# Two-layer transformer trunk with three attention mixers, gated merge and final normalisation

A Trainium2 kernel in Tile, and a series of changes to it. Each change is traced through the code, then its result is given.

Each layer normalises and modulates x into split high and low parts `uh` and `ul`, projects them on PE, runs three attention mixers (c, b, a), merges their gated outputs and adds the result to x. `Weave` turns Python generators into one list of items: `first_phase`, `v_phase` and `out_phase` run alone, while the indexer, top-k, mixers, `by_tile` and `ada_stream` are interleaved by cost, waits and events. Weights stream through `wp` tiles by SP DMA; all but the modulation weights are split on ACT and POOL before PE uses them. Tagged tiles of `sb` and banks of `ps` (z 2, s 5, y 1) carry the rest, with DVE and ACT evacuating the banks and POOL sharing the elementwise work in SBUF. Tile orders every access and every slot reuse; the `need` and `put` events keep a slot's last reader ahead of its next writer in the code.

## The inputs

The reference program's inputs, by name, type and shape:

~~~text
x: float32 [1, 512, 1024]
c: float32 [1, 1024]
norm_g: float32 [2, 1024]
w_ada: float32 [2, 1024, 3072]
b_ada: float32 [2, 3072]
w_in: float32 [2, 1024, 8772]
sinks: float32 [2, 8]
w_br_a: float32 [2, 512, 1024]
w_br_b: float32 [2, 512, 1024]
w_br_c: float32 [2, 512, 1024]
w_out: float32 [2, 1024, 1024]
final_g: float32 [1024]
~~~

## The kernel

This version passes the check below.

~~~python
from contextlib import ExitStack
import numpy as np
import concourse.bass as bass
import concourse.tile as tile
from concourse import mybir
from concourse._compat import with_exitstack
import concourse._compat as _compat
def _quiet(msg, *args, **kwargs):
    pass
_compat.warn_once_per_call_stack = _quiet
_compat.log.warn_once_per_call_stack = _quiet
try:
    import concourse.bass as _b
    _b.log.warn_once_per_call_stack = _quiet
except Exception:
    pass
F32 = mybir.dt.float32
F32R = mybir.dt.float32r
BF16 = mybir.dt.bfloat16
AF = mybir.ActivationFunctionType
OP = mybir.AluOpType
D = 1024
S = 512
P = 128
KT = D // P
L = 2
EPS = 1e-6
NEG = -1.0e30
LOW = -3.0e38
TOPK = 128
SIZES = (512, 512, 512, 512, 256, 64, 4, 512, 128, 128, 512, 512, 512, 512, 512, 1024, 1024, 1024)
NAMES = ("aq", "ak", "av", "ag", "iq", "ik", "iw", "bq", "bk", "bv", "bg", "cq", "ck", "cv", "cg", "ma", "mb", "mc")
OFFS = dict(zip(NAMES, np.cumsum((0,) + SIZES)[:-1].tolist()))
def _cols(name, lo, n):
    return list(range(OFFS[name] + lo, OFFS[name] + lo + n))
FIRST = (
    ("ikb0", _cols("ik", 0, 64) + _cols("bk", 0, 64)),
    ("ikb1", _cols("bk", 64, 64) + _cols("ik", 0, 64)),
    ("iq0", _cols("iq", 0, 128)),
    ("iq1", _cols("iq", 128, 128)),
    ("cg0", _cols("cg", 0, 128)),
    ("cg1", _cols("cg", 128, 128)),
    ("cg2", _cols("cg", 256, 128)),
)
NF = len(FIRST)
TILES = (
    [("cg3", _cols("cg", 384, 128))]
    + [(f"{n}{i}", _cols(n, 128 * i, 128)) for n in ("cq", "ck", "bq", "bg", "aq", "ak", "ag") for i in range(4)]
    + [(f"{n}{i}", _cols(n, 128 * i, 128)) for n in ("mc", "mb", "ma") for i in range(8)]
)
TIDX = {n: i for i, (n, _) in enumerate(TILES)}
NT = len(TILES)
VCOLS = _cols("cv", 0, 512) + _cols("bv", 0, 128) + _cols("av", 0, 512) + _cols("iw", 0, 4)
VGRP = (386, 386, 384)
VOFF = (0, 386, 772)
class Weave:
    def __init__(self):
        self.items = []
        self.now = 0.0
        self.events = set()
    def run(self, streams):
        live = [[g, 0.0, None] for g in streams]
        while live:
            done = False
            for st in live:
                if st[1] > self.now:
                    continue
                if st[2] is not None:
                    if not (st[2]() if callable(st[2]) else st[2] in self.events):
                        continue
                    st[2] = None
                try:
                    item = next(st[0])
                except StopIteration:
                    live.remove(st)
                    done = True
                    break
                kind = item[0]
                if kind == "wait":
                    st[1] = self.now + item[1]
                elif kind == "need":
                    st[2] = item[1]
                elif kind == "set":
                    self.events.add(item[1])
                else:
                    self.items.append(item[2:])
                    self.now += item[1]
                done = True
                break
            if not done:
                later = [s[1] for s in live if s[1] > self.now]
                assert later, [s[2] for s in live]
                self.now = min(later)
def by_tile(wv, *gens):
    live = [[g, None] for g in gens]
    def ready(s):
        return s[1] is None or s[1] in wv.events
    while live:
        s = next((s for s in live if ready(s)), None)
        if s is None:
            yield need(lambda: any(ready(s) for s in live))
            continue
        s[1] = None
        try:
            item = next(s[0])
        except StopIteration:
            live.remove(s)
            continue
        if isinstance(item, list):
            for it in item:
                yield it
        elif item[0] == "need":
            s[1] = item[1]
        else:
            yield item
def op(cost, fn, *chunks):
    return ("op", cost, fn, chunks)
def wait(ns):
    return ("wait", ns)
def need(e):
    return ("need", e)
def put(e):
    return ("set", e)
@with_exitstack
def trunk(ctx, tc, xT, cT, gT, fgT, adaT, w_ss, w_gt, w_first, w_t, w_v, w_br, w_o, sinks, rope, consts, out):
    nc = tc.nc
    PE, ACT, DVE, POOL, SP = nc.tensor, nc.scalar, nc.vector, nc.gpsimd, nc.sync
    const = ctx.enter_context(tc.tile_pool(name="const", bufs=1))
    wp = ctx.enter_context(tc.tile_pool(name="wp", bufs=4))
    sb = ctx.enter_context(tc.tile_pool(name="sb", bufs=1))
    ps = ctx.enter_context(tc.tile_pool(name="ps", bufs=1, space=bass.MemoryType.PSUM))
    dram = ctx.enter_context(tc.tile_pool(name="dram", bufs=1, space=bass.MemoryType.DRAM))
    PE_ = PE
    def bank(tag, bufs):
        return ps.tile([P, S], F32, name="ps_" + tag, tag=tag, bufs=bufs)
    def zbank():
        return bank("z", 2)
    def sbank():
        return bank("s", 5)
    def ybank():
        return bank("y", 1)
    def t512(tag, bufs, dt=F32, w=S):
        return sb.tile([P, w], dt, name=tag, tag=tag, bufs=bufs)
    def mm(o, lhsT, rhs, start, stop=True):
        PE_.matmul(o, lhsT, rhs, start=start, stop=stop, skip_group_check=True)
    f = lambda ap: ap.bitcast(F32)
    ACT.preload_act_table_set("natural_log_exp_and_others")
    xin = [sb.tile([P, S], F32, name=f"xm{k}", tag=f"xm{k}") for k in range(KT)]
    for k in range(KT):
        SP.dma_start(xin[k], xT[:, k])
    small = const.tile([P, 8 + 8 * L + 8 + 24 * L], F32)
    SP.dma_start(small[:, 0:8], cT)
    SP.dma_start(small[:, 8:8 + 8 * L], gT)
    SP.dma_start(small[:, 8 + 8 * L:16 + 8 * L], fgT)
    SP.dma_start(small[:, 16 + 8 * L:], adaT)
    csb = small[:, 0:8]
    g_sb = [small[:, 8 + 8 * l:16 + 8 * l] for l in range(L)]
    fg_sb = small[:, 8 + 8 * L:16 + 8 * L]
    b_ada = [small[:, 16 + 8 * L + 24 * l:16 + 8 * L + 24 * l + 24] for l in range(L)]
    ones = const.tile([P, P], F32)
    DVE.memset(ones, 1.0)
    epst = const.tile([P, 1], F32)
    DVE.memset(epst, EPS)
    cs = const.tile([P, 8], F32)
    cs1 = const.tile([P, 8], F32)
    class Chunks:
        LD, LS = 5, 2
        def __init__(self, seq):
            self.seq = seq
            self.raw, self.split = {}, {}
            self.used = set()
            self.nload = self.nsplit = 0
        def load(self, upto):
            while self.nload < min(upto + 1, len(self.seq)):
                i = self.nload
                if i >= 4 and i - 4 not in self.used:
                    break
                src, is_raw = self.seq[i]
                n = src.shape[1]
                t = wp.tile([P, S], F32, name="wstage", tag="wstage")
                SP.dma_start(t[:, :n], src)
                self.raw[i] = (t, n)
                self.nload += 1
        def do_split(self, upto):
            while self.nsplit < min(upto + 1, len(self.seq)):
                i = self.nsplit
                if i >= self.nload:
                    break
                if not self.seq[i][1]:
                    t, n = self.raw.pop(i)
                    h = wp.tile([P, S], F32R, name="whi", tag="whi")
                    lo = wp.tile([P, S], F32R, name="wlo", tag="wlo")
                    ACT.copy(h[:, :n], t[:, :n])
                    POOL.tensor_tensor(out=lo[:, :n], in0=t[:, :n], in1=f(h[:, :n]), op=OP.subtract)
                    self.split[i] = (h, lo)
                    self.used.add(i)
                self.nsplit += 1
        def ahead(self, i):
            self.load(i + self.LD)
            self.do_split(i + self.LS)
            self.load(i + self.LD)
        def get(self, i):
            if self.seq[i][1]:
                self.used.add(i)
                return self.raw.pop(i)[0]
            return self.split.pop(i)
    st = {}
    mods = [const.tile([P, 24], F32, name=f"mods{l}") for l in range(L)]
    amul = [const.tile([P, 8], F32, name=f"amul{l}") for l in range(L)]
    def ada_ss(l, j, q):
        def fn(w):
            if q == 0:
                st["acc"] = sb.tile([P, 256], F32, name="acc", tag="acc", bufs=2)
            acc = st["acc"]
            for i in range(2):
                kk = 2 * q + i
                wk = w[:, 256 * i:256 * i + 256]
                if kk == 0:
                    DVE.tensor_scalar(acc, wk, cs[:, kk:kk + 1], None, op0=OP.mult)
                else:
                    DVE.scalar_tensor_tensor(acc, wk, cs[:, kk:kk + 1], acc, op0=OP.mult, op1=OP.add)
            if q == 3:
                p = st["modbank"][:, 2 * j:2 * j + 2] if l == 0 else ybank()
                mm(p[:, 0:1], acc[:, 0:128], ones[:, 0:1], True)
                mm(p[:, 1:2], acc[:, 128:256], ones[:, 0:1], False)
                m = mods[l]
                DVE.tensor_tensor(out=m[:, j:j + 1], in0=p[:, 0:1], in1=b_ada[l][:, j:j + 1], op=OP.add)
                DVE.scalar_tensor_tensor(m[:, 8 + j:9 + j], p[:, 1:2], 1.0, b_ada[l][:, 8 + j:9 + j], op0=OP.add, op1=OP.add)
                DVE.tensor_tensor(out=amul[l][:, j:j + 1], in0=m[:, 8 + j:9 + j], in1=g_sb[l][:, j:j + 1], op=OP.mult)
        return op(0, fn, (w_ss[l, j, q], True))
    def ada_g(l, j, q):
        def fn(w):
            if q == 0:
                st["accg"] = sb.tile([P, 128], F32, name="accg", tag="accg", bufs=2)
            acc = st["accg"]
            for i in range(4):
                kk = 4 * q + i
                wk = w[:, 128 * i:128 * i + 128]
                if kk == 0:
                    DVE.tensor_scalar(acc, wk, cs[:, kk:kk + 1], None, op0=OP.mult)
                else:
                    DVE.scalar_tensor_tensor(acc, wk, cs[:, kk:kk + 1], acc, op0=OP.mult, op1=OP.add)
            if q == 1:
                p = ybank()
                mm(p[:, 0:1], acc, ones[:, 0:1], True)
                DVE.tensor_tensor(out=mods[l][:, 16 + j:17 + j], in0=p[:, 0:1], in1=b_ada[l][:, 16 + j:17 + j], op=OP.add)
        return op(0, fn, (w_gt[l, j, q], True))
    def square(k, xk):
        if k == 0:
            st["sq"] = t512("m2", 1)
            ACT.activation(st["sq"], xk, AF.Square)
        else:
            t = t512("e", 2)
            ACT.activation(t, xk, AF.Square)
            DVE.tensor_tensor(out=st["sq"], in0=st["sq"], in1=t, op=OP.add)
    def rstd():
        p = zbank()
        mm(p, ones, st["sq"], True)
        t = t512("zs", 2)
        ACT.activation(t, p, AF.Ln, bias=epst, scale=1.0 / D)
        ACT.activation(t, t, AF.Exp, scale=-0.5)
        st["rstd"] = t
    def make_u(l, k, xk):
        t = t512("e", 2)
        sh = mods[l][:, k:k + 1]
        DVE.scalar_tensor_tensor(t, xk, amul[l][:, k:k + 1], st["rstd"], op0=OP.mult, op1=OP.mult)
        uh = t512(f"uh{k}", 1, F32R)
        ul = t512(f"ul{k}", 1, F32R)
        ACT.activation(uh, t, AF.Identity, bias=sh)
        DVE.scalar_tensor_tensor(ul, t, sh, f(uh), op0=OP.add, op1=OP.subtract)
        st["uh"][k], st["ul"][k] = uh, ul
    def sigmoid_from(z, s=None):
        e = t512("e", 2)
        ACT.activation(e, z, AF.Exp, scale=-1.0)
        DVE.tensor_scalar(e, e, 1.0e19, None, op0=OP.min)
        ACT.activation(e, e, AF.Ln, bias=1.0)
        s = e if s is None else s
        ACT.activation(s, e, AF.Exp, scale=-1.0)
        return s
    def gate_evac(z, name):
        s = sigmoid_from(z)
        g = t512("G", 3)
        DVE.tensor_tensor(out=g, in0=z, in1=s, op=OP.mult)
        st[name] = g
    def m_evac(z, name):
        st[name] = sigmoid_from(z, t512("sm", 2))
    def rope_evac(z):
        zs = t512("zs", 2)
        m2 = t512("m2", 1)
        ACT.copy(zs, z)
        DVE.tensor_tensor(out=m2, in0=zs, in1=sin_t, op=OP.mult)
        POOL.tensor_tensor(out=zs, in0=zs, in1=cos_t, op=OP.mult)
        for a, b in ((0, 32), (32, 0), (64, 96), (96, 64)):
            DVE.tensor_tensor(out=zs[a:a + 32], in0=zs[a:a + 32], in1=m2[b:b + 32], op=OP.add)
        return zs
    H0, H1 = slice(0, 64), slice(64, 128)
    def stack_q(r, scale=None, sbuf=True):
        q = sb.tile([P, 2, S], F32R, name="Q", tag="Q", bufs=2)
        for e, (a, b) in enumerate(((H0, H1), (H1, H0))):
            if scale is None:
                ACT.copy(q[a, e], r[a])
                (POOL if sbuf and e else DVE).tensor_tensor(out=q[b, e], in0=r[a], in1=f(q[a, e]), op=OP.subtract)
            else:
                ACT.activation(q[a, e], r[a], AF.Copy, scale=scale)
                DVE.scalar_tensor_tensor(q[b, e], r[a], scale, f(q[a, e]), op0=OP.mult, op1=OP.subtract)
        return q
    def stack_k_half(r, a, kh, kl, e, sbuf=True):
        b = H1 if a == H0 else H0
        ACT.copy(kh[a, e], r[a])
        ACT.copy(kh[b, e], f(kh[a, e]))
        (POOL if sbuf and a == H1 else DVE).tensor_tensor(out=kl[a], in0=r[a], in1=f(kh[a, e]), op=OP.subtract)
    def new_k():
        kh = sb.tile([P, 2, S], F32R, name="KH", tag="KH", bufs=2)
        kl = sb.tile([P, S], F32R, name="KL", tag="KL", bufs=2)
        return kh, kl
    def stack_kb(r, a, b, kv):
        kh, kl = st["kb"]
        ACT.copy(kh[a, kv], r[a])
        ACT.copy(kh[b, kv], f(kh[a, kv]))
        POOL.tensor_tensor(out=kl[a, kv], in0=r[a], in1=f(kh[a, kv]), op=OP.subtract)
        DVE.tensor_tensor(out=kl[b, kv], in0=r[a], in1=f(kh[a, kv]), op=OP.subtract)
    def stack_k(r, sbuf=True):
        kh, kl = new_k()
        stack_k_half(r, H0, kh, kl, 0, sbuf)
        stack_k_half(r, H1, kh, kl, 1, sbuf)
        return kh, kl
    def evac(name, z):
        kind = name[:2]
        if kind in ("ag", "bg", "cg"):
            gate_evac(z, name)
        elif kind in ("ma", "mb", "mc"):
            m_evac(z, name)
        elif kind == "cq":
            st[name] = stack_q(z, 0.125, sbuf=False)
        elif kind == "ck":
            st[name] = stack_k(z, sbuf=False)
        elif kind in ("aq", "bq", "iq"):
            st[name] = stack_q(rope_evac(z))
        elif kind == "ak":
            st[name] = stack_k(rope_evac(z))
        elif name == "ikb0":
            r = rope_evac(z)
            st["ki"] = new_k()
            st["kb"] = tuple(sb.tile([P, 2, S], F32R, name="KB" + n, tag="KB" + n) for n in "hl")
            ACT.copy(st["ki"][0][H0, 0], r[H0])
            ACT.copy(st["ki"][0][H1, 0], f(st["ki"][0][H0, 0]))
            DVE.tensor_tensor(out=st["ki"][1][H0], in0=r[H0], in1=f(st["ki"][0][H0, 0]), op=OP.subtract)
            stack_kb(r, H1, H0, 0)
        elif name == "ikb1":
            r = rope_evac(z)
            stack_kb(r, H0, H1, 1)
            DVE.tensor_tensor(out=st["ki"][1][H1], in0=r[H1], in1=f(st["ki"][0][H1, 0]), op=OP.subtract)
    def ttile(l, name):
        def half(h):
            def fn(w):
                if h == 0:
                    st["zt", name] = zbank()
                z = st["zt", name]
                hi, lo = w
                for i in range(4):
                    k = 4 * h + i
                    wh, wl = hi[:, 128 * i:128 * i + 128], lo[:, 128 * i:128 * i + 128]
                    mm(z, wh, st["uh"][k], k == 0, False)
                    mm(z, wh, st["ul"][k], False, False)
                    mm(z, wl, st["uh"][k], False, k == 7)
                if h == 1:
                    evac(name, st.pop(("zt", name)))
            return op(2600, fn, (w_t[l, TIDX[name], h], False))
        return [half(0), half(1)]
    def first_phase(l):
        def prep():
            st["uh"], st["ul"] = [None] * KT, [None] * KT
            st["modbank"] = zbank() if l == 0 else None
            st["first"] = [sbank() for _ in range(5)] + [ybank(), zbank()]
        yield op(0, prep)
        for k in range(KT):
            if l == 0:
                for q in range(4):
                    yield ada_ss(0, k, q)
            def fn(w0, w1, k=k):
                make_u(l, k, st["x"][k])
                fb = st["first"]
                if l == 0 and k == 2:
                    load_consts()
                for i in range(NF):
                    hi, lo = (w0, w1)[i // 4]
                    c = slice(128 * (i % 4), 128 * (i % 4) + 128)
                    mm(fb[i], hi[:, c], st["uh"][k], k == 0, False)
                    mm(fb[i], hi[:, c], st["ul"][k], False, False)
                    mm(fb[i], lo[:, c], st["uh"][k], False, k == 7)
                    if k == 7:
                        evac(FIRST[i][0], fb[i])
            yield op(4500, fn, (w_first[l, k, :, 0:512], False), (w_first[l, k, :, 512:896], False))
    def v_phase(l):
        def prep():
            st["vc"] = sb.tile([P, 4, S], F32, name="vc", tag="vc")
            st["va"] = sb.tile([P, 4, S], F32, name="va", tag="va")
            st["vb"] = sb.tile([P, 4, P], F32, name="vb", tag="vb")
            st["iw"] = sb.tile([P, 4, 4], F32, name="iw", tag="iw")
        yield op(0, prep)
        dests = (("vc", 0, 512, 1.0), ("vb", 512, 640, 1.0), ("va", 640, 1152, 1.0), ("iw", 1152, 1156, 0.0625))
        for g in range(3):
            n, o = VGRP[g], VOFF[g]
            for k in range(KT):
                def fn(w, g=g, k=k, n=n, o=o):
                    if k == 0:
                        st["vps"] = [sbank(), zbank(), zbank(), ybank()] if g == 1 else [sbank() for _ in range(4)]
                    hi, lo = w
                    for t in range(4):
                        z = st["vps"][t]
                        ts = slice(128 * t, 128 * t + 128)
                        mm(z[:, :n], st["uh"][k][:, ts], hi[:, :n], k == 0, False)
                        mm(z[:, :n], st["uh"][k][:, ts], lo[:, :n], False, False)
                        mm(z[:, :n], st["ul"][k][:, ts], hi[:, :n], False, k == 7)
                        if k == 7:
                            for name, a, b, sc in dests:
                                a0, b0 = max(a, o), min(b, o + n)
                                if a0 < b0:
                                    dst = st[name][:, t, a0 - a:b0 - a]
                                    src = z[:, a0 - o:b0 - o]
                                    if name == "iw":
                                        DVE.tensor_scalar(dst, src, sc, None, op0=OP.mult)
                                    elif t % 2:
                                        ACT.copy(dst, src)
                                    else:
                                        DVE.tensor_copy(out=dst, in_=src)
                yield op(1930, fn, (w_v[l, g, k][:, :n], False))
    def indexer():
        def dots(i, h):
            W = 128 * (i + 1)
            def fn():
                p = sbank()
                q = st[f"iq{h // 2}"]
                e = h % 2
                hp = (H0, H1)[e]
                kh, kl = st["ki"]
                ts = slice(128 * i, 128 * i + 128)
                mm(p[:, :W], q[:, e, ts], kh[:, 0, :W], True)
                mm(p[:, :W], q[hp, e, ts], kl[hp, :W], False)
                r = t512("e", 2)
                ACT.activation(r[:, :W], p[:, :W], AF.Relu)
                if h == 0:
                    st["score", i] = sb.tile([P, W], F32, name=f"score{i}", tag=f"score{i}")
                s = st["score", i]
                acc = tri0[:, 384 - 128 * i:512] if h == 0 else s
                DVE.scalar_tensor_tensor(s, r[:, :W], st["iw"][:, i, h:h + 1], acc, op0=OP.mult, op1=OP.add)
            return op(2 * W / 2.4, fn)
        for h in range(4):
            for i in (1, 2, 3):
                yield dots(i, h)
                yield wait(700)
        yield put("idx")
    def topk():
        yield need("idx")
        for i in (1, 2, 3):
            W = 128 * (i + 1)
            for n in range(TOPK // 8):
                def fn(i=i):
                    s = st["score", i]
                    m8 = sb.tile([P, 8], F32, name="m8", tag="m8", bufs=2)
                    DVE.max(m8, s)
                    DVE.match_replace(s, m8, s, LOW)
                yield op(0, fn)
                yield wait(1500 + 2 * W)
            def fin(i=i):
                s = st["score", i]
                DVE.tensor_scalar(s, s, -2.0e38, NEG, op0=OP.is_gt, op1=OP.mult)
            yield op(0, fin)
        yield put("topk")
    def finish_pair(b, p, y):
        t = t512("e", 2)
        DVE.tensor_tensor(out=t, in0=y, in1=st.pop(f"{b}g{p}"), op=OP.mult)
        yh = t512("yh", 5, F32R)
        yl = t512("yl", 5, F32R)
        ACT.copy(yh, t)
        POOL.tensor_tensor(out=yl, in0=t, in1=f(yh), op=OP.subtract)
        st[f"y{b}", p] = (yh, yl)
    CB = ((0, 0), (1, 0), (2, 0), (2, 256))
    def c_qk(h):
        def fn():
            p, e = h // 2, h % 2
            q = st[f"cq{p}"]
            kh, kl = st[f"ck{p}"]
            hp = (H0, H1)[e]
            zb = [None] * 3
            sp, sh, sl = [None] * 3, [None] * 3, [None] * 3
            for bk, js in ((2, (2, 3)), (1, (1,)), (0, (0,))):
                zb[bk] = sbank()
                for j in js:
                    c0 = CB[j][1]
                    W = S - 128 * j
                    o = zb[bk][:, c0:c0 + W]
                    ks = slice(128 * j, 128 * j + 128)
                    mm(o, kh[:, e, ks], q[:, e, 128 * j:], c0 == 0)
                    mm(o, kl[hp, ks], q[hp, e, 128 * j:], False)
                    mm(zb[bk][:, c0:c0 + 128], ident_b, cmask_b, False)
                W = (512, 384, 384)[bk]
                z = zb[bk][:, :W]
                t = t512("e", 2)[:, :W]
                ACT.activation(t, z, AF.Abs)
                ACT.activation(t, t, AF.Exp, scale=-1.0)
                ACT.activation(t, t, AF.Ln, bias=1.0)
                sp = t512("t", 9)[:, :W]
                DVE.scalar_tensor_tensor(sp, z, 0.0, t, op0=OP.max, op1=OP.add)
                sh[bk] = t512("sph", 3, F32R)[:, :W]
                sl[bk] = t512("spl", 3, F32R)[:, :W]
                DVE.tensor_copy(out=sh[bk], in_=sp)
                POOL.tensor_tensor(out=sl[bk], in0=sp, in1=f(sh[bk]), op=OP.subtract)
            st["c", h] = (zb, sh, sl)
        return op(1350, fn)
    def c_acc(h):
        def fn():
            zb, sh, sl = st.pop(("c", h))
            at = [None] * 3
            for bk, js in ((2, (3, 2)), (1, (1,)), (0, (0,))):
                for j in js:
                    c0 = CB[j][1]
                    for jj in range(j, 4):
                        d0 = CB[jj][1]
                        W = S - 128 * jj
                        o = zb[bk][:, c0 + 128 * (jj - j):c0 + 128 * (jj - j) + W]
                        m = ntri if jj == j else nones
                        for s in (sh, sl):
                            mm(o, m, s[CB[jj][0]][:, d0:d0 + W], False)
                W = (512, 384, 384)[bk]
                at[bk] = t512("t", 9)
                ACT.activation(at[bk][:, :W], zb[bk][:, :W], AF.Exp)
            st["a", h] = at
        return op(2200, fn)
    def c_pv(p):
        def fn():
            y = ybank()
            at = [st.pop(("a", 2 * p + e)) for e in range(2)]
            for j in range(4):
                bk, c0 = CB[j]
                W = S - 128 * j
                for e in range(2):
                    h = 2 * p + e
                    mm(y[64 * e:64 * e + 64, 128 * j:], st["vc"][:, j, 64 * h:64 * h + 64], at[e][bk][:, c0:c0 + W], j == 0)
            finish_pair("c", p, y)
        return op(2200, fn)
    def mixer_c():
        for p in range(4):
            yield need(f"ck{p}")
            yield wait(2500)
            for e in range(2):
                yield c_qk(2 * p + e)
                yield wait(6500)
                yield c_acc(2 * p + e)
                yield wait(1800)
            yield put(f"cfree{p}")
            yield need(f"cg{p}")
            yield c_pv(p)
            yield wait(1500)
        yield put("yc")
    AB = {3: (0, 0), 2: (1, 0), 0: (1, 384), 1: (2, 0)}
    AT = ((0, 0), (1, 0), (2, 0), (1, 384))
    BB = {2: (0, 0), 3: (0, 256), 1: (1, 0), 0: (1, 256)}
    BT = ((0, 0), (0, 256), (1, 0), (1, 256))
    def softmax_qk(b, h):
        def fn():
            p, e = h // 2, h % 2
            hp = (H0, H1)[e]
            q = st[f"{b}q{p}"]
            pb = [sbank() for _ in range(3 if b == "a" else 2)]
            pt = [t512("t", 9) for _ in pb]
            mx = sb.tile([P, 4], F32, name="mx", tag="mx", bufs=3)
            for i in ((3, 2, 0, 1) if b == "a" else (2, 3, 1, 0)):
                ts = slice(128 * i, 128 * i + 128)
                if b == "a":
                    kh, kl = st[f"ak{p}"]
                    bk, c0 = AB[i]
                    k0, W = 0, 128 * (i + 1)
                    kk, ke = kl[hp], kh[:, e]
                    lq = q[hp, e, ts]
                    mask = st["score", i] if i else tri0[:, 384:512]
                else:
                    kh, kl = st["kb"]
                    kv = h // 4
                    bk, c0 = BB[i]
                    k0, W = max(0, 128 * (i - 1)), 256 if i else 128
                    kk, ke = kl[hp, kv], kh[:, kv]
                    lq = q[hp, e, ts]
                    mask = band if i else band[:, 128:256]
                o = pb[bk][:, c0:c0 + W]
                mm(o, q[:, e, ts], ke[:, k0:k0 + W], c0 == 0)
                mm(o, lq, kk[:, k0:k0 + W], False)
                DVE.tensor_tensor_reduce(out=pt[bk][:, c0:c0 + W], in0=o, in1=mask, scale=1.0, scalar=LOW,
                                         op0=OP.add, op1=OP.max, accum_out=mx[:, i:i + 1])
            st["p", h] = (pt, mx)
        return op(950 if b == "a" else 700, fn)
    def softmax(b, h):
        pt, mx = st["p", h]
        nm = sb.tile([P, 4], F32, name="nm", tag="nm", bufs=3)
        den = sb.tile([P, 4], F32, name="den", tag="den", bufs=3)
        if b == "a":
            DVE.tensor_scalar(nm, mx, -0.125, None, op0=OP.mult)
        else:
            DVE.tensor_scalar(nm, mx, st["sk"][:, st["l"], 1, h:h + 1], -0.125, op0=OP.max, op1=OP.mult)
        for i in range(4):
            bk, c0 = (AB if b == "a" else BB)[i]
            W = 128 * (i + 1) if b == "a" else (256 if i else 128)
            t = pt[bk][:, c0:c0 + W]
            ACT.activation(t, t, AF.Exp, bias=nm[:, i:i + 1], scale=0.125, accum_out=den[:, i:i + 1])
        if b == "b":
            es = sb.tile([P, 4], F32, name="es", tag="es", bufs=3)
            ACT.activation(es, nm, AF.Exp, bias=st["sk"][:, st["l"], 0, h:h + 1])
            DVE.tensor_tensor(out=den, in0=den, in1=es, op=OP.add)
        DVE.reciprocal(den, den)
        for i in range(4):
            bk, c0 = (AB if b == "a" else BB)[i]
            W = 128 * (i + 1) if b == "a" else (256 if i else 128)
            t = pt[bk][:, c0:c0 + W]
            DVE.tensor_scalar(t, t, den[:, i:i + 1], None, op0=OP.mult)
    def softmax_tr(b, h):
        def fn():
            pt, _ = st.pop(("p", h))
            n = 3 if b == "a" else 2
            tb = [sbank() for _ in range(n)]
            PT = [t512("t", 9) for _ in range(n)]
            for bk in range(n):
                for j in range(4):
                    if (AT if b == "a" else BT)[j][0] != bk:
                        continue
                    c0 = (AT if b == "a" else BT)[j][1]
                    for i in (range(j, 4) if b == "a" else range(j, min(4, j + 2))):
                        sbk, s0 = (AB if b == "a" else BB)[i]
                        kc = 128 * j if b == "a" else 128 * (j - max(0, i - 1))
                        src = pt[sbk][:, s0 + kc:s0 + kc + 128]
                        PE.transpose(tb[bk][:, c0 + 128 * (i - j):c0 + 128 * (i - j) + 128], src, ident)
                W = (512, 512, 256)[bk] if b == "a" else (512, 384)[bk]
                if bk % 2:
                    DVE.tensor_copy(out=PT[bk][:, :W], in_=tb[bk][:, :W])
                else:
                    ACT.copy(PT[bk][:, :W], tb[bk][:, :W])
            st["pt", h] = PT
        return op(1090 if b == "a" else 760, fn)
    def softmax_pv(b, p):
        def fn():
            y = ybank()
            PT = [st.pop(("pt", 2 * p + e)) for e in range(2)]
            for j in range(4):
                bk, c0 = (AT if b == "a" else BT)[j]
                W = S - 128 * j if b == "a" else min(256, S - 128 * j)
                for e in range(2):
                    h = 2 * p + e
                    v = st["va"][:, j, 64 * h:64 * h + 64] if b == "a" else st["vb"][:, j, 64 * (h // 4):64 * (h // 4) + 64]
                    mm(y[64 * e:64 * e + 64, 128 * j:128 * j + W], v, PT[e][bk][:, c0:c0 + W], j == 0)
            finish_pair(b, p, y)
        return op(2200 if b == "a" else 1500, fn)
    def mixer_ab(b):
        yield need("yc" if b == "b" else "yb")
        if b == "a":
            yield need("topk")
        for p in range(4):
            yield need(f"ak{p}" if b == "a" else f"bq{p}")
            yield wait(4500)
            for e in range(2):
                h = 2 * p + e
                yield softmax_qk(b, h)
                yield op(0, lambda h=h: softmax(b, h))
                yield wait(4500)
                yield softmax_tr(b, h)
                yield wait(1500)
            yield put(f"{b}free{p}")
            yield need(f"{b}g{p}")
            if p:
                yield need("brc" if b == "b" else "brb")
            yield softmax_pv(b, p)
            yield wait(1500)
        yield put("y" + b)
    def prep_stream(l):
        for b in "cba":
            for p in range(4):
                if b == "c" and p < 2:
                    yield need("idx")
                elif p >= 2:
                    yield need(f"{b}free{p - 2}")
                elif b == "b":
                    yield need(f"cfree{p + 2}")
                elif b == "a":
                    yield need(f"bfree{p + 2}")
                yield ttile(l, f"{b}q{p}")
                if b != "b":
                    yield ttile(l, f"{b}k{p}")
                    yield put(f"{b}k{p}")
                else:
                    yield put(f"bq{p}")
                if b != "c" or p == 3:
                    yield ttile(l, f"{b}g{p}")
                yield put(f"{b}g{p}")
    def branch_item(l, b, d):
        def fn(w):
            z = zbank()
            hi, lo = w
            for k in range(4):
                yh, yl = st[f"y{b}", k]
                wh, wl = hi[:, 128 * k:128 * k + 128], lo[:, 128 * k:128 * k + 128]
                mm(z, wh, yh, k == 0, False)
                mm(z, wh, yl, False, False)
                mm(z, wl, yh, False, k == 3)
            s = st.pop(f"m{b}{d}")
            if b == "c":
                st["mg", d] = sb.tile([P, S], F32, name=f"mg{d}", tag=f"xm{d}")
                DVE.tensor_tensor(out=st["mg", d], in0=z, in1=s, op=OP.mult)
                return
            g = st["mg", d]
            DVE.tensor_tensor(out=s, in0=z, in1=s, op=OP.mult)
            POOL.tensor_tensor(out=g, in0=g, in1=s, op=OP.add)
            if b == "a":
                if d % 4 == 0:
                    st["mh", d // 4] = sb.tile([P, 4, S], F32R, name="mh", tag=("vc", "va")[d // 4])
                if d % 2 == 0:
                    st["ml", d // 2] = sb.tile([P, 2, S], F32R, name="ml", tag="Q" if d < 4 else "KH", bufs=2)
                mh, ml = st["mh", d // 4][:, d % 4], st["ml", d // 2][:, d % 2]
                ACT.copy(mh, g)
                POOL.tensor_tensor(out=ml, in0=g, in1=f(mh), op=OP.subtract)
        return op(2600, fn, (w_br["abc".index(b)][l, d], False))
    def fill_stream(l):
        for b in "cba":
            yield need("y" + b)
            for d in range(KT):
                yield ttile(l, f"m{b}{d}")
                yield [branch_item(l, b, d)]
            yield put("br" + b)
        yield put("merged")
    def ada_stream(l):
        if l + 1 < L:
            for j in range(KT):
                for q in range(4):
                    yield ada_ss(l + 1, j, q)
                    yield wait(5000)
        for j in range(KT):
            for q in range(2):
                yield ada_g(l, j, q)
                yield wait(5000)
    def out_phase(l):
        def begin():
            st["xn"] = [None] * KT
        yield op(0, begin)
        for d in range(KT):
            for h in range(2):
                def fn(w, d=d, h=h):
                    if h == 0:
                        st["oz"] = zbank()
                        st["xr"] = t512("G", 3)
                        SP.dma_start(st["xr"], xT[:, d] if l == 0 else st["xsave"][d])
                    z = st["oz"]
                    hi, lo = w
                    for i in range(4):
                        k = 4 * h + i
                        wh, wl = hi[:, 128 * i:128 * i + 128], lo[:, 128 * i:128 * i + 128]
                        mh, ml = st["mh", k // 4][:, k % 4], st["ml", k // 2][:, k % 2]
                        mm(z, wh, mh, k == 0, False)
                        mm(z, wh, ml, False, False)
                        mm(z, wl, mh, False, k == 7)
                    if h == 1:
                        xn = sb.tile([P, S], F32, name=f"xm{d}", tag=f"xm{d}")
                        DVE.scalar_tensor_tensor(xn, z, mods[l][:, 16 + d:17 + d], st["xr"], op0=OP.mult, op1=OP.add)
                        st["xn"][d] = xn
                        square(d, xn)
                        if l + 1 < L:
                            if d == 0:
                                st["xsave"] = [dram.tile([P, S], F32, name=f"xsave{k}") for k in range(KT)]
                            ACT.dma_start(st["xsave"][d], xn)
                yield op(2600, fn, (w_o[l, d, h], False))
        def end():
            st["x"] = st["xn"]
            rstd()
        yield op(0, end)
    wv = Weave()
    def start():
        nonlocal sin_t, cos_t, tri0, band, ident, ident_b, cmask_b, ntri, nones
        st["x"] = xin
        for k in range(KT):
            square(k, xin[k])
        ACT.activation(cs1, csb, AF.Exp, scale=-1.0)
        DVE.tensor_scalar(cs1, cs1, 1.0e38, 1.0, op0=OP.min, op1=OP.add)
        DVE.reciprocal(cs1, cs1)
        DVE.tensor_tensor(out=cs, in0=csb, in1=cs1, op=OP.mult)
        rstd()
    sin_t = cos_t = tri0 = band = ident = ident_b = cmask_b = ntri = nones = None
    def load_consts():
        nonlocal sin_t, cos_t, tri0, band, ident, ident_b, cmask_b, ntri, nones
        rt = const.tile([P, 2, S], F32)
        SP.dma_start(rt, rope)
        cos_t, sin_t = rt[:, 0], rt[:, 1]
        cb = const.tile([P, 1280], F32)
        SP.dma_start(cb, consts)
        tri0, band, ident = cb[:, 0:512], cb[:, 512:768], cb[:, 768:896]
        ident_b = const.tile([P, P], BF16)
        POOL.tensor_copy(out=ident_b, in_=ident)
        cmask_b = const.tile([P, P], BF16)
        POOL.tensor_copy(out=cmask_b, in_=cb[:, 896:1024])
        ntri = const.tile([P, P], F32R)
        POOL.tensor_copy(out=ntri, in_=cb[:, 1024:1152])
        nones = const.tile([P, P], F32R)
        POOL.tensor_copy(out=nones, in_=cb[:, 1152:1280])
        sk = const.tile([P, L, 2, 8], F32)
        SP.dma_start(sk[:, :, 0], sinks)
        POOL.tensor_scalar(sk[:, :, 1], sk[:, :, 0], 8.0, None, op0=OP.mult)
        st["sk"] = sk
    def one(fn):
        yield op(0, fn)
    wv.run([one(start)])
    for l in range(L):
        def layer_begin(l=l):
            st["l"] = l
        wv.run([one(layer_begin)])
        wv.run([first_phase(l)])
        wv.run([v_phase(l)])
        wv.events.clear()
        wv.events.update({"cg0", "cg1", "cg2"})
        wv.run([indexer(), topk(), mixer_c(), mixer_ab("b"), mixer_ab("a"), by_tile(wv, prep_stream(l), fill_stream(l)), ada_stream(l)])
        wv.run([out_phase(l)])
    def last():
        for k in range(KT):
            o = t512("t", 9)
            DVE.scalar_tensor_tensor(o, st["x"][k], fg_sb[:, k:k + 1], st["rstd"], op0=OP.mult, op1=OP.mult)
            SP.dma_start(out[:, k], o)
    wv.run([one(last)])
    seq = [c for _, chunks in wv.items for c in chunks]
    ch = Chunks(seq)
    pos = 0
    for fn, chunks in wv.items:
        args = []
        for _ in chunks:
            ch.ahead(pos)
            pos += 1
        args = [ch.get(pos - len(chunks) + i) for i in range(len(chunks))]
        fn(*args)
def _layout(inputs):
    a = {n: np.asarray(v) for n, v in inputs.items()}
    f32 = np.float32
    x, c = a["x"], a["c"]
    def feat(v, n):
        return np.ascontiguousarray(v.reshape(n, P).T)
    A = {}
    A["xT"] = np.ascontiguousarray(x[0].T.reshape(KT, P, S).transpose(1, 0, 2))
    A["cT"] = feat(c[0], KT)
    A["gT"] = np.concatenate([feat(a["norm_g"][l], KT) for l in range(L)], 1)
    A["fgT"] = feat(a["final_g"], KT)
    A["adaT"] = np.concatenate([feat(a["b_ada"][l], 24) for l in range(L)], 1)
    wa = a["w_ada"].reshape(L, KT, P, 3, KT, P)
    ss = wa[:, :, :, 0:2].transpose(0, 4, 1, 2, 3, 5).reshape(L, KT, 4, 2, P, 256)
    A["w_ss"] = np.ascontiguousarray(ss.transpose(0, 1, 2, 4, 3, 5)).reshape(L, KT, 4, P, 512)
    gt = wa[:, :, :, 2].transpose(0, 3, 1, 2, 4).reshape(L, KT, 2, 4, P, P)
    A["w_gt"] = np.ascontiguousarray(gt.transpose(0, 1, 2, 4, 3, 5)).reshape(L, KT, 2, P, 512)
    wi = a["w_in"].reshape(L, KT, P, -1)
    first = np.array([c for _, cc in FIRST for c in cc])
    A["w_first"] = np.ascontiguousarray(wi[:, :, :, first])
    tcols = np.array([c for _, cc in TILES for c in cc])
    wt = wi[:, :, :, tcols].reshape(L, 2, 4, P, NT, P)
    A["w_t"] = np.ascontiguousarray(wt.transpose(0, 4, 1, 3, 2, 5)).reshape(L, NT, 2, P, 512)
    wv = np.zeros((L, 3, KT, P, 386), f32)
    vc = np.array(VCOLS)
    for g in range(3):
        wv[:, g, :, :, :VGRP[g]] = wi[:, :, :, vc[VOFF[g]:VOFF[g] + VGRP[g]]]
    A["w_v"] = wv
    for n in "abc":
        w = a["w_br_" + n].reshape(L, 4, P, KT, P)
        A["w_br_" + n] = np.ascontiguousarray(w.transpose(0, 3, 2, 1, 4)).reshape(L, KT, P, 512)
    w = a["w_out"].reshape(L, 2, 4, P, KT, P)
    A["w_o"] = np.ascontiguousarray(w.transpose(0, 4, 1, 3, 2, 5)).reshape(L, KT, 2, P, 512)
    A["sinks"] = np.ascontiguousarray(np.broadcast_to(a["sinks"].reshape(1, L, 8), (P, L, 8)))
    inv = (f32(1) / np.power(10000.0, np.arange(0, 64, 2) / 64.0).astype(f32)).astype(f32)
    ang = (np.arange(S, dtype=f32)[None, :] * inv[:, None]).astype(f32)
    cos, sin = np.cos(ang).astype(f32), np.sin(ang).astype(f32)
    A["rope"] = np.ascontiguousarray(np.stack([np.tile(cos, (4, 1)), np.concatenate([sin, -sin, sin, -sin], 0)], 1))
    r, q = np.arange(P)[:, None], np.arange(P)[None, :]
    tri0 = np.zeros((P, 512), f32)
    tri0[:, 384:] = np.where(q <= r, 0, NEG)
    kk = np.arange(256)[None, :]
    band = np.where((kk <= r + 128) & (kk > r), 0, NEG)
    cmask = np.where(r >= q, NEG, 0)
    ntri = np.where(r >= q, -1, 0)
    A["consts"] = np.concatenate([tri0, band, np.eye(P), cmask, ntri, np.full((P, P), -1)], 1).astype(f32)
    return A
def kernel(**inputs):
    import concourse.bacc as bacc
    from concourse.bass_utils import run_bass_kernel_spmd
    A = _layout(inputs)
    nc = bacc.Bacc("TRN2", target_bir_lowering=False, num_devices=1)
    t = {n: nc.dram_tensor("in_" + n, v.shape, mybir.dt.from_np(v.dtype), kind="ExternalInput").ap() for n, v in A.items()}
    o = nc.dram_tensor("out_0", (P, KT, S), F32, kind="ExternalOutput").ap()
    with tile.TileContext(nc) as tc:
        trunk(tc, t["xT"], t["cT"], t["gT"], t["fgT"], t["adaT"], t["w_ss"], t["w_gt"], t["w_first"], t["w_t"], t["w_v"],
              [t["w_br_" + n] for n in "abc"], t["w_o"], t["sinks"], t["rope"], t["consts"], o)
    r = run_bass_kernel_spmd(nc, [{"in_" + n: v for n, v in A.items()}], core_ids=[0])
    y = np.asarray(r.results[0]["out_0"])
    return np.ascontiguousarray(y.transpose(2, 1, 0).reshape(1, S, D))
~~~

## The check

Each version is built for the chip and then run in the instruction-level simulator with its race detector on. The run must end, and the outputs must be finite and agree with the reference within bounds. A version can fail by a data race (a PSUM bank conflict among them), a semaphore race, a deadlock, NaN or inf, wrong values, a read of memory that it has not written, or a refusal by the build. The simulator fills memory that was never written with NaN and refuses most reads of bytes that still belong to an earlier tile. Tile gives a tile its slot at its first write; tiles of one tag take their slots in the order in which the code first writes them, while other ready work may be reordered; a deadlock over slots is found when the kernel is built.

## Change 1, to the kernel above

~~~diff
--- before.py
+++ after.py
@@ -256,7 +256,7 @@
     def rstd():
         p = zbank()
         mm(p, ones, st["sq"], True)
-        t = t512("zs", 2)
+        t = t512("rstd", 1)
         ACT.activation(t, p, AF.Ln, bias=epst, scale=1.0 / D)
         ACT.activation(t, t, AF.Exp, scale=-0.5)
         st["rstd"] = t
~~~

The change gives the tile written by `rstd()` a tag of its own, `rstd` with one buffer, in place of a slot of the two-buffer `zs` tag. Two things are to be checked: whether every read of `st["rstd"]` in `make_u` and `last` precedes the write that next takes the single slot, and whether the `sb` pool still fits in SBUF with a further [P, S] F32 tile.

`rstd()` runs in `start`, then at the end of `out_phase(0)` and of `out_phase(1)`. Its three tiles are read by the eight `make_u` calls of layer 0, the eight of layer 1, and `last`. Each group of reads stands before the next `ACT.activation(t, p, AF.Ln, ...)`, so one slot serves all three.

`rope_evac` still names `t512("zs", 2)`, so the new tag frees nothing and adds 2 KiB per partition. Without it `sb` holds, in KiB: `xm` 16, `uh`/`ul` 32, `vc`/`va` 16, `yh`/`yl` 20, `t` 18, `sph`/`spl` 12, `Q`/`KH`/`KL` 20, `KB` 8, `G` 6, `e`/`zs`/`sm` 12, `m2`/`vb` 4, `acc`/`accg` 3, scores 4.5, and 0.5 of small tiles padded to 32 bytes. That is 172, now 174.

`wp` takes 3 tags x 4 x 2 = 24 KiB and `const` 11.78 KiB. The Trainium skill, page "SBUF — State Buffer", gives 208 KiB usable per partition, which leaves at most 172.22 KiB. The `sb` pool cannot be placed.

Verdict: the build refuses it.

Result: the version was refused by the build.

~~~text
ValueError: Not enough space for pool "sb" with 174 kb per partition, max_allocated=0 in MemoryType.SB. There was 172.0625 kb per partition left
  Pool allocated at kernel.py:130
  line 887, in kernel: trunk(tc, t["xT"], t["cT"], t["gT"], t["fgT"], t["adaT"], t["w_ss"], t["w_gt"], t["w_first"], t["w_t"], t["w_v"],
~~~

## Change 2, to the kernel above

~~~diff
--- before.py
+++ after.py
@@ -209,6 +209,9 @@
     amul = [const.tile([P, 8], F32, name=f"amul{l}") for l in range(L)]
     def ada_ss(l, j, q):
         def fn(w):
+            ada_step(l, j, q, w)
+        return op(0, fn, (w_ss[l, j][:, S * q:S * q + S], True))
+    def ada_step(l, j, q, w):
             if q == 0:
                 st["acc"] = sb.tile([P, 256], F32, name="acc", tag="acc", bufs=2)
             acc = st["acc"]
@@ -227,7 +230,14 @@
                 DVE.tensor_tensor(out=m[:, j:j + 1], in0=p[:, 0:1], in1=b_ada[l][:, j:j + 1], op=OP.add)
                 DVE.scalar_tensor_tensor(m[:, 8 + j:9 + j], p[:, 1:2], 1.0, b_ada[l][:, 8 + j:9 + j], op0=OP.add, op1=OP.add)
                 DVE.tensor_tensor(out=amul[l][:, j:j + 1], in0=m[:, 8 + j:9 + j], in1=g_sb[l][:, j:j + 1], op=OP.mult)
-        return op(0, fn, (w_ss[l, j, q], True))
+    def ada_first(j):
+        def fn():
+            w = sb.tile([P, 4 * S], F32, name="wada", tag=("vc", "va")[j % 2])
+            for q in range(4):
+                SP.dma_start(w[:, S * q:S * q + S], w_ss[0, j][:, S * q:S * q + S])
+            for q in range(4):
+                ada_step(0, j, q, w[:, S * q:S * q + S])
+        return op(0, fn)
     def ada_g(l, j, q):
         def fn(w):
             if q == 0:
@@ -375,8 +385,7 @@
         yield op(0, prep)
         for k in range(KT):
             if l == 0:
-                for q in range(4):
-                    yield ada_ss(0, k, q)
+                yield ada_first(k)
             def fn(w0, w1, k=k):
                 make_u(l, k, st["x"][k])
                 fb = st["first"]
@@ -718,22 +727,23 @@
         return op(2600, fn, (w_br["abc".index(b)][l, d], False))
     def fill_stream(l):
         for b in "cba":
-            yield need("y" + b)
             for d in range(KT):
                 yield ttile(l, f"m{b}{d}")
+                if d == 0:
+                    yield need("y" + b)
                 yield [branch_item(l, b, d)]
             yield put("br" + b)
         yield put("merged")
     def ada_stream(l):
+        for j in range(KT):
+            for q in range(2):
+                yield ada_g(l, j, q)
+                yield wait(5000)
         if l + 1 < L:
             for j in range(KT):
                 for q in range(4):
                     yield ada_ss(l + 1, j, q)
                     yield wait(5000)
-        for j in range(KT):
-            for q in range(2):
-                yield ada_g(l, j, q)
-                yield wait(5000)
     def out_phase(l):
         def begin():
             st["xn"] = [None] * KT
@@ -843,7 +853,7 @@
     A["adaT"] = np.concatenate([feat(a["b_ada"][l], 24) for l in range(L)], 1)
     wa = a["w_ada"].reshape(L, KT, P, 3, KT, P)
     ss = wa[:, :, :, 0:2].transpose(0, 4, 1, 2, 3, 5).reshape(L, KT, 4, 2, P, 256)
-    A["w_ss"] = np.ascontiguousarray(ss.transpose(0, 1, 2, 4, 3, 5)).reshape(L, KT, 4, P, 512)
+    A["w_ss"] = np.ascontiguousarray(ss.transpose(0, 1, 4, 2, 3, 5)).reshape(L, KT, P, 2048)
     gt = wa[:, :, :, 2].transpose(0, 3, 1, 2, 4).reshape(L, KT, 2, 4, P, P)
     A["w_gt"] = np.ascontiguousarray(gt.transpose(0, 1, 2, 4, 3, 5)).reshape(L, KT, 2, P, 512)
     wi = a["w_in"].reshape(L, KT, P, -1)
@@ -883,7 +893,7 @@
     nc = bacc.Bacc("TRN2", target_bir_lowering=False, num_devices=1)
     t = {n: nc.dram_tensor("in_" + n, v.shape, mybir.dt.from_np(v.dtype), kind="ExternalInput").ap() for n, v in A.items()}
     o = nc.dram_tensor("out_0", (P, KT, S), F32, kind="ExternalOutput").ap()
-    with tile.TileContext(nc) as tc:
+    with tile.TileContext(nc, schedule_with_timeline_sim=True) as tc:
         trunk(tc, t["xT"], t["cT"], t["gT"], t["fgT"], t["adaT"], t["w_ss"], t["w_gt"], t["w_first"], t["w_t"], t["w_v"],
               [t["w_br_" + n] for n in "abc"], t["w_o"], t["sinks"], t["rope"], t["consts"], o)
     r = run_bass_kernel_spmd(nc, [{"in_" + n: v for n, v in A.items()}], core_ids=[0])
~~~

The change re-lays `w_ss`, loads layer 0's modulation weights through `wada` tiles in the `vc` and `va` slots, reorders `fill_stream` and `ada_stream`, and passes `schedule_with_timeline_sim=True`. Two things are to be checked: whether each `wada` is filled and released before its slot's next writer, and whether computing `m{b}0` ahead of `need("y" + b)` leaves `sm` and `zbank` waits free of a cycle.

`ada_first(j)` fills `wada` with four DMAs of 512 columns: 8 KiB, the size of `vc` and `va`, so `sb` does not grow. `transpose(0, 1, 4, 2, 3, 5)` puts block q of `w_ss[0, j]` at columns 512q, where `ada_step` reads it. Eight DVE instructions of the same item read `wada` j. The slot's next writer is `wada` j+2 or, for j = 6 and 7, the evacuations of `v_phase`, all later in the code.

In the mixer weave only `by_tile` takes `sm` and `zbank`. `m{b}0` writes one `sm` tile and `branch_item` 0 reads it before `m{b}1` is written, so one of two slots is live. A `ttile` bank spans two adjacent halves and is read by `evac`. While the fill stream waits for `y`, `by_tile` still serves `prep_stream`, so the mixers proceed.

`ada_g` still writes columns 16 to 23 before `out_phase`. Whatever the scheduling flag reorders, tiles of one tag are first written in code order, and every slot wait names earlier code, so no circle closes.

Verdict: it passes the check.

Result: the version passed the check.

## Change 3, to the kernel above

~~~diff
--- before.py
+++ after.py
@@ -470,8 +470,8 @@
     def finish_pair(b, p, y):
         t = t512("e", 2)
         DVE.tensor_tensor(out=t, in0=y, in1=st.pop(f"{b}g{p}"), op=OP.mult)
-        yh = t512("yh", 5, F32R)
-        yl = t512("yl", 5, F32R)
+        yh = t512("yh", 6, F32R)
+        yl = t512("yl", 6, F32R)
         ACT.copy(yh, t)
         POOL.tensor_tensor(out=yl, in0=t, in1=f(yh), op=OP.subtract)
         st[f"y{b}", p] = (yh, yl)
~~~

The change raises the buffer count of the `yh` and `yl` tags in `finish_pair` from five to six each. Two things are to be checked: whether the `sb` pool still fits in SBUF beside `const` and `wp` with two further [P, S] F32R tiles, and whether each `st[f"y{b}", p]` pair keeps its slots until the last `branch_item` that reads it.

One `yh` or `yl` slot is [P, S] F32R, 2 KiB per partition, so the two tags grow from 20 to 24 KiB. The other `sb` tags hold, in KiB: `xm` 16, `uh`/`ul` 32, `vc`/`va` 16, `t` 18, `sph`/`spl` 12, `Q`/`KH`/`KL` 20, `KB` 8, `G` 6, `e`/`zs`/`sm` 12, `m2`/`vb` 4, `acc`/`accg` 3, scores 4.5 and 0.5 of small tiles padded to 32 bytes, which is 152. The pool asks for 176.

Ahead of it stand `wp` with 3 x 4 x 2 = 24 KiB and `const` with 11.78 KiB, of which `rt` and `cb` are 9. By the Trainium skill, page "SBUF — State Buffer", 208 KiB of a partition is usable. At most 172.22 KiB is left, 3.78 short.

The slots themselves are kept long enough. Mixer c fills four pairs and `softmax_pv("b", 0)` a fifth; `need("brc")` and `need("brb")` hold the later pairs behind the branch items. None of this is ever run, because `sb` cannot be placed.

Verdict: the build refuses it.

Result: the version was refused by the build.

~~~text
ValueError: Not enough space for pool "sb" with 176 kb per partition, max_allocated=0 in MemoryType.SB. There was 172.0625 kb per partition left
  Pool allocated at kernel.py:130
  line 887, in kernel: trunk(tc, t["xT"], t["cT"], t["gT"], t["fgT"], t["adaT"], t["w_ss"], t["w_gt"], t["w_first"], t["w_t"], t["w_v"],
~~~

## Change 4, on top of change 2

~~~diff
--- before.py
+++ after.py
@@ -735,10 +735,6 @@
             yield put("br" + b)
         yield put("merged")
     def ada_stream(l):
-        for j in range(KT):
-            for q in range(2):
-                yield ada_g(l, j, q)
-                yield wait(5000)
         if l + 1 < L:
             for j in range(KT):
                 for q in range(4):
~~~

The change deletes from `ada_stream` the loop that yields `ada_g`, leaving only the `ada_ss` steps for the next layer. Two things are to be checked: whether `Weave.run` ends properly when `ada_stream` yields nothing in the last layer, and whether columns 16 to 23 of `mods[l]` are written before `out_phase` reads them.

In layer 1 the test `l + 1 < L` is false, so `ada_stream(1)` has nothing to yield. It is still a generator: the first `next(st[0])` raises `StopIteration`, and `live.remove(st)` drops it. Every event that the other streams need is put by `indexer`, `topk`, the mixers, `prep_stream` or `fill_stream`. `Weave.run` therefore ends.

`mods[l]` is [P, 24]. `ada_step` writes `m[:, j:j + 1]` and `m[:, 8 + j:9 + j]` for j = 0 to 7, which is columns 0 to 15. The line that writes `mods[l][:, 16 + j:17 + j]` stands in `ada_g`, and the deleted loop held its only call.

The tile has its slot from the column writes of `ada_first(0)`, so the build accepts the code. In `out_phase(0)`, at d = 0 and h = 1, `DVE.scalar_tensor_tensor(xn, z, mods[l][:, 16 + d:17 + d], ...)` takes column 16 of `mods0` as its scalar. Those bytes were never written, and the simulator stops there. On a chip, leftover bytes would scale the layer's update.

Verdict: it reads memory that it has not written, or goes out of bounds.

Result: the version read memory that it had not written, or went out of bounds.

~~~text
RuntimeError: Attempt to read data for sbuf tensor mods0_97 (id: 19) accessed memory that's uninitialized
~~~

## Change 5, to the kernel above

~~~diff
--- before.py
+++ after.py
@@ -730,10 +730,6 @@
                 for q in range(4):
                     yield ada_ss(l + 1, j, q)
                     yield wait(5000)
-        for j in range(KT):
-            for q in range(2):
-                yield ada_g(l, j, q)
-                yield wait(5000)
     def out_phase(l):
         def begin():
             st["xn"] = [None] * KT
~~~

The change removes the `ada_g` loop that closes `ada_stream`, so the stream yields only `ada_ss` for the following layer. Two things are to be checked: whether every column of `mods[l]` that `out_phase` takes as a scalar has a writer, and whether the streams in `wv.run` still complete when `ada_stream` is empty for the last layer.

`out_phase` multiplies by `mods[l][:, 16 + d:17 + d]` for d = 0 to 7, so it takes columns 16 to 23 of a [P, 24] tile. `ada_ss` writes `m[:, j:j + 1]` and `m[:, 8 + j:9 + j]`, columns 0 to 15. Columns 16 to 23 are written by the `DVE.tensor_tensor` in `ada_g`, whose only call stood in the deleted loop. They have no writer.

The streams do complete. `ada_stream(0)` yields 32 `ada_ss(1, j, q)` items; `ada_stream(1)` raises `StopIteration` at its first `next` and leaves `live`. The events that the mixers, `prep_stream` and `fill_stream` need are put by those streams, the indexer and `topk`.

The items are thus emitted in full, and `mods[0]` holds a slot from the writes of `first_phase(0)`. The first bad read is in `out_phase(0)`, at d = 0 and h = 1: the DVE scalar operand is column 16 of `mods0`, memory never written. On a chip it would supply an arbitrary gate to the residual, so the fault is real there too.

Verdict: it reads memory that it has not written, or goes out of bounds.

Result: the version read memory that it had not written, or went out of bounds.

~~~text
RuntimeError: Attempt to read data for sbuf tensor mods0_97 (id: 19) accessed memory that's uninitialized
~~~

## Change 6, to the kernel above

~~~diff
--- before.py
+++ after.py
@@ -130,6 +130,7 @@
     sb = ctx.enter_context(tc.tile_pool(name="sb", bufs=1))
     ps = ctx.enter_context(tc.tile_pool(name="ps", bufs=1, space=bass.MemoryType.PSUM))
     dram = ctx.enter_context(tc.tile_pool(name="dram", bufs=1, space=bass.MemoryType.DRAM))
+    ctx.enter_context(tc.manual_schedule())
     PE_ = PE
     def bank(tag, bufs):
         return ps.tile([P, S], F32, name="ps_" + tag, tag=tag, bufs=bufs)
@@ -272,10 +273,9 @@
     def sigmoid_from(z, s=None):
         e = t512("e", 2)
         ACT.activation(e, z, AF.Exp, scale=-1.0)
-        DVE.tensor_scalar(e, e, 1.0e19, None, op0=OP.min)
-        ACT.activation(e, e, AF.Ln, bias=1.0)
+        POOL.tensor_scalar(e, e, 1.0e38, 1.0, op0=OP.min, op1=OP.add)
         s = e if s is None else s
-        ACT.activation(s, e, AF.Exp, scale=-1.0)
+        DVE.reciprocal(s, e)
         return s
     def gate_evac(z, name):
         s = sigmoid_from(z)
@@ -611,7 +611,7 @@
             bk, c0 = (AB if b == "a" else BB)[i]
             W = 128 * (i + 1) if b == "a" else (256 if i else 128)
             t = pt[bk][:, c0:c0 + W]
-            DVE.tensor_scalar(t, t, den[:, i:i + 1], None, op0=OP.mult)
+            POOL.tensor_scalar(t, t, den[:, i:i + 1], None, op0=OP.mult)
     def softmax_tr(b, h):
         def fn():
             pt, _ = st.pop(("p", h))
~~~

The change enters `tc.manual_schedule()`, computes the sigmoid with a `POOL.tensor_scalar` and a `DVE.reciprocal`, and moves the softmax normalisation to POOL. Two things are to be checked: whether the printed order lets every tagged slot be released without an engine waiting on its own later work, and whether the operands now given to POOL lie in SBUF and stay finite through the reciprocal.

`e` and `m2` tiles are consumed in the item that fills them, or before `rstd()` returns. Mixer a takes 3 `pt` and 3 `PT` of the nine `t` slots per head; tile n+9 is written after the transposes or `softmax_pv` that read tile n. Reuse of `Q`, `KH` and `G` stands behind `idx`, `cfree`, `bfree` and `afree`, that of `yh` behind `brc` and `brb`. `load` issues chunk i once chunk i-4 is in `used`, and the `rstd()` tile in `zs` is last read by `make_u(7)`, before `ikb1` takes its slot. `c_qk` holds three of the five `s` banks until `c_acc`, and no other item takes one in between. Every wait names an instruction emitted earlier, so in the order of the code the first one outstanding can always go.

POOL may not touch PSUM (the Trainium skill, "PSUM — Partial Sum Buffer"). `e`, `pt` and `den` are `sb` tiles, and ACT alone reads `z` in `sigmoid_from`. An overflow of `exp(-z)` is capped at 1.0e38 and 1.0 is added, so `e` lies between 1 and 1.0e38. Its reciprocal is finite, and is the sigmoid.

Verdict: it passes the check.

Result: the version passed the check.

## Change 7, on top of change 2

~~~diff
--- before.py
+++ after.py
@@ -727,10 +727,9 @@
         return op(2600, fn, (w_br["abc".index(b)][l, d], False))
     def fill_stream(l):
         for b in "cba":
+            yield need("y" + b)
             for d in range(KT):
                 yield ttile(l, f"m{b}{d}")
-                if d == 0:
-                    yield need("y" + b)
                 yield [branch_item(l, b, d)]
             yield put("br" + b)
         yield put("merged")
~~~

The change moves `need("y" + b)` in `fill_stream` back ahead of the loop, so no `m{b}0` tile is emitted before its mixer's last item. Two things are to be checked: whether each `y` event can be set without work that `fill_stream` now holds back, and whether the resulting order of first writes to `sm` and `zbank` leaves their slot waits free of a cycle.

`yc` is put after `c_pv(3)`, which needs `ck0` to `ck3` and `cg0` to `cg3`. The first three gates are preset; the rest come from `prep_stream`, whose c part waits on `idx` and `cfree`. `yb` needs `yc`, the `bq` and `bg` tiles, and `brc` from p = 1 on; `brc` follows eight c branch items that need `yc` alone. `ya` likewise needs `brb`, which needs `yb`. The chain is yc, brc, yb, brb, ya, and `by_tile` serves whichever of its two streams is ready. No `y` waits for work held behind the same `y`.

After the event the order is `m{b}0`, `branch_item` 0, `m{b}1`, `branch_item` 1, and so on. Each `sm` tile is read by its branch item before the next is written, so one of two slots is live.

The halves of a `ttile` are adjacent in `by_tile` and `evac` reads the bank in the second; a branch item fills and reads its own bank. The other streams of the weave use `sbank` and `ybank`. Every slot wait points backwards in the code.

Verdict: it passes the check.

Result: the version passed the check.

## Change 8, on top of change 2

~~~diff
--- before.py
+++ after.py
@@ -744,6 +744,10 @@
                 for q in range(4):
                     yield ada_ss(l + 1, j, q)
                     yield wait(5000)
+        for j in range(KT):
+            for q in range(2):
+                yield ada_g(l, j, q)
+                yield wait(5000)
     def out_phase(l):
         def begin():
             st["xn"] = [None] * KT
~~~

The change appends a second `ada_g` loop to `ada_stream` after the `ada_ss` steps, so the gate columns are computed again in each layer. Two things are to be checked: whether the additional `ybank`, `accg` and `wstage` tiles are each released before their slots are needed again, and whether the repeated writes to `mods[l]` leave the right values for `out_phase`.

Layer 0 now has 16 `ada_g`, 32 `ada_ss` and 16 `ada_g` items, layer 1 has 32 `ada_g`. `ybank` has one slot: at q = 1 the matmul fills it and `DVE.tensor_tensor` reads it in the same item, and `ada_step` for l = 1, `c_pv` and `softmax_pv` also finish it within one item. An `accg` opens at q = 0 and is last read at q = 1; the stream is sequential, so the next one finds a free slot of two. A raw chunk is marked in `used` by `get`, its item's reads follow, and only a later `ahead` loads chunk i+4 into a `wstage` slot. All these waits name earlier code.

The second pass begins with `tensor_scalar` on a fresh `accg`, from the same `w_gt[l, j, q]` and the same `cs`, and adds the same `b_ada[l]` column. It rewrites columns 16 to 23 with equal values; `ada_step` touches columns 0 to 15 of the next layer's tile. Both passes end inside the weave that precedes `wv.run([out_phase(l)])`, so its scalars are complete.

Verdict: it passes the check.

Result: the version passed the check.
